# A change to a kernel

A Trainium2 kernel in raw Bass. Each change is traced through the code before it is run; then its result is given, and at the end why.

## The inputs

From the reference program:

~~~python
D_MODEL = 1024
BATCH = 1
SEQ = 512
DEPTH = 1
GRID_W = 64
CTX_LEN = 256
N_DA_HEADS = 4
DA_HEAD_DIM = 64
DA_V_DIM = 2 * DA_HEAD_DIM
QK_WIDTH = N_DA_HEADS * 2 * DA_HEAD_DIM
ATTN_WIDTH = N_DA_HEADS * DA_V_DIM
N_FOURIER_GROUPS = 4
FOURIER_GROUP_DIM = 128
FOURIER_WIDTH = N_FOURIER_GROUPS * FOURIER_GROUP_DIM
MIX_WIDTH = ATTN_WIDTH + FOURIER_WIDTH
IN_PROJ_WIDTH = 2 * QK_WIDTH + ATTN_WIDTH + FOURIER_WIDTH
ROPE_THETA = 10000.0
ROPE_AXIS_DIM = DA_HEAD_DIM // 2
Q_BLOCK = 128
N_GROUPS = 4
EXPERTS_PER_GROUP = 8
N_EXPERTS = N_GROUPS * EXPERTS_PER_GROUP
TOP_K = 2
D_EXPERT = 512
MOE_BLOCK = 128
N_MOD = 6
EPS = 1e-6
SB_HEADS = 8
SB_HEAD_DIM = 64
SB_WIDTH = SB_HEADS * SB_HEAD_DIM
SB_BLOCK = 128
GDN_HEADS = 4
GDN_HEAD_DIM = 128
GDN_WIDTH = GDN_HEADS * GDN_HEAD_DIM
GDN_CHUNK = 64
CONV_K = 4
SPLIT_SIZES = (3 * SB_WIDTH, SB_WIDTH, 3 * GDN_WIDTH, GDN_WIDTH, GDN_HEADS, GDN_HEADS, D_MODEL, D_MODEL)
_drawn_inputs = setup_inputs
def setup_inputs(seed=0):
    out = dict(first_inputs(seed))
    for name, value in second_inputs(seed + 1).items():
        if name != "x":
            out[name + "_2"] = value
    return out
def setup_inputs(seed=0):
    import zlib
    import numpy as np
    out = dict(_drawn_inputs(seed))
    spreads = {}
    factors = {'g_mix_norm': 7.408,
     'g_ffn_norm': 3.528,
     'lambda_q1': 8.0,
     'lambda_k1': 8.0,
     'lambda_k2': 36.392,
     'g_subln': 8.0,
     'b_router_group': 8.0,
     'b_router_expert': 6.302}
    for name, (base, spread) in spreads.items():
        noise = np.random.default_rng([zlib.crc32(name.encode()), seed]).standard_normal(out[name].shape)
        drawn = base * np.exp(spread * noise) if base else spread * noise
        out[name] = __import__('jax').numpy.asarray(drawn.astype(out[name].dtype))
    for name, factor in factors.items():
        out[name] = (out[name] * factor).astype(out[name].dtype)
    return out
~~~

## The kernel

This version passes the check below. Parts that the changes do not touch are left out, as marked.

~~~python
import math
from contextlib import ExitStack
import concourse.bass as bass
from concourse import mybir
import numpy as np
F32 = mybir.dt.float32
I32 = mybir.dt.int32
U32 = mybir.dt.uint32
ALU = mybir.AluOpType
ACT = mybir.ActivationFunctionType
AX = mybir.AxisListType
P = 128
D = 1024
KD = D // P
S = 512
NT = S // P
CTX = 256
NC = CTX // P
NKEY = CTX + S
KT = NKEY // P
H = 4
HD = 64
EPS = 1e-6
NEXP, NGRP, EPG = 32, 4, 8
CAP = 64
ROUNDS = S // CAP
NO_TOKEN = 4096
RING = 6
BLK = 4096
HS = 8
CHUNK = 64
LAMBDA_INIT = 0.8 - 0.6 * math.exp(-0.3 * 0)
B_ADA0, B_F, B_V, B_Q, B_K = 0, 4, 5, 6, 7
B_ADA1, B_WOUT = 8, 16
B_MOE = 18
B_SECOND = B_MOE + 3 * NEXP
SECOND = ["q", "k", "v", "gate_s", "gk", "gv", "gq", "gate_g", "ms0", "w_branch_sb_2", "ms1", "mg0", "w_branch_gdn_2", "mg1"]
RING2 = 4
CLEARED = {"cs": 1, "qscale": 3, "qz": 5, "fill": 6, "xg": 9, "stage": 10, "wab": 11, "qs": 13, "state": 16}
BROADCAST = {"lambda": 1, "gt1": 3, "ffn": 11, "rbias": 12, "postb": 13}
def from_where(**counts):
    out, n = {}, 0
    for name, steps in counts.items():
        out[name] = n
        n += steps
    return out
RMS = from_where(rstd=1, orstd=H, rstd1=NT, rstd2=NT, rstd3=NT, ors2=1, frs=NT)
SMALL_EXP = from_where(c_exp=1, lambda_exp=1, router_exp=2, alog_exp=1, dt_ln=1, beta_exp=1, egc=1)
TENSOR_STEP = from_where(mod_turned=1, wcs_mm=1, logits_turned=1, ranks_mm=1, stage_turned=1, ab_mm=1, rows_turned=1)
VECTOR_STEP = from_where(modr_zero=1, silu_c=1, normed=NT + NC, lambda_sums=2, gains=2, wcs=2, chosen=1, flag=1, slots=1, row_numbers=1, prew=1, rows_zero=1, dt_abs=1, to_last=1)
def count_steps(kinds):
    out = {}
    for pair in range(2):
        for lv, group in kinds:
            for p in range(2):
                for kind in group:
                    key = (kind, 2 * pair + p) + ((lv,) if lv else ())
                    out[key] = len(out) + 1
    return out
SOLVE_MM = count_steps([(0, ["grow", "kk"]), (0, ["brow", "qk"]), (0, ["k", "v"]), (0, ["u0"])]
                       + [(lv, g) for lv in range(1, 6) for g in (["y"], ["t", "u"] if lv < 5 else ["u"])]
                       + [(0, ["u", "w"])])
SOLVE_DVE = count_steps([(0, ["dec", "egl", "half"]), (0, ["mt", "intra", "qe", "u0"]), (0, ["krhs", "kdec", "vrhs"]), (0, ["t0"])]
                        + [(lv, ["t", "u"] if lv < 5 else ["u"]) for lv in range(1, 6)] + [(0, ["w"])])
STICK_PLAN = []
# ... lines 66 to 113 left out
SQUARES = constants()["names"]
def program(nc, a, t, out, scratch):
    ctx = ExitStack()
    made = {}
    def sem(name):
        if name not in made:
            made[name] = ctx.enter_context(nc.semaphore(name))
        return made[name]
    with ctx:
        ring = ctx.enter_context(nc.sbuf_tensor("ring", [P, RING, BLK], F32))
        arena = ctx.enter_context(nc.sbuf_tensor("arena", [P, 28560], F32))
        ps = ctx.enter_context(nc.psum_tensor("ps", [P, 8, 512], F32))
        def at(word, *shape):
            n = math.prod(shape)
            v = arena[:, word:word + n]
            if len(shape) == 1:
                return v
            names = "abcd"[:len(shape)]
            return v.rearrange(f"p ({' '.join(names)}) -> p {' '.join(names)}",
                               **{x: n_ for x, n_ in zip(names[1:], shape[1:])})
        def bank(b, n=512):
            return ps[:, b, 0:n]
        def banks(b, n):
            return ps[:, b:b + -(-n // 512), :].rearrange("p a b -> p (a b)")[:, 0:n]
        def block(n):
            return ring[:, n % RING, :].rearrange("p (k n) -> p k n", k=KD)
        def block4(n):
            return ring[:, n % RING, :].rearrange("p (k n) -> p k n", k=4)
# ... lines 142 to 150 left out
        mix_att = at(11264, H, S)
        prT = at(13312, KT, P)
        ex = at(14080, 2, 2, NKEY)
        oh = at(17152, 256)
# ... lines 155 to 167 left out
        IDENT, ONES, ROT, COS, SIN, BEFORE = (sq[:, n, :] for n in range(6))
# ... lines 169 to 171 left out
        def col(n, w=1):
            return small[:, n:n + w]
# ... lines 174 to 207 left out
        def rv(word, *shape):
            n = math.prod(shape)
            return rt[:, word:word + n].rearrange("p (a b) -> p a b", b=shape[-1]) if len(shape) > 1 else rt[:, word:word + n]
        L = rv(0, NT, 36)
# ... lines 212 to 264 left out
        NEG_FROM, NEG_ONES, CAUSAL = (sq2[:, n, :] for n in range(3))
        JOIN = [sq2[:, 3 + n, :] for n in range(6)]
# ... lines 267 to 312 left out
        def cols(w, at_, n=512, pk=False):
            way = "(p k) n -> p k n" if pk else "(k p) n -> p k n"
            return w[:, at_:at_ + n].rearrange(way, p=P)
# ... lines 316 to 326 left out
        def second_weights():
            for name in SECOND:
                if name in COLS2:
                    yield cols(a["w_in_2"][0], COLS2[name])
                else:
                    yield a[name][0].rearrange("(k p) n -> p k n", p=P)
            for j in range(2):
                yield cols(a["w_out_2"][0], 512 * j)
        def expert_weights(e):
            one = bass.ds(e, 1)
            return (a["w_gate"][0, one].rearrange("a (k p) n -> p (a k) n", p=P),
                    a["w_up"][0, one].rearrange("a (k p) n -> p (a k) n", p=P),
                    a["w_down"][0, one].rearrange("a (k p) n -> p (a k) n", p=P))
        def oz(q):
            return rope.rearrange("p a b -> p (a b)")[:, q * P:(q + 1) * P]
        act_count = [0]
        def act_link(act, ins):
            act_count[0] += 1
            ins.then_inc(sem("act_chain"), 1)
            act.wait_ge(sem("act_chain"), act_count[0])
        def act_norm(act, n):
            act.wait_ge(sem("gss_mm"), n + 1)
            if n >= 2:
                act.wait_ge(sem("gnormed"), n - 1)
            act_link(act, nc.scalar.activation(cv[:, n % 2, :], bank(5 + n % 3), ACT.Ln, bias=eps))
            if n < H:
                nc.scalar.activation(cv[:, n % 2, :], cv[:, n % 2, :], ACT.Exp, scale=-0.5).then_inc(sem("gexp"), 1)
            else:
                nc.scalar.activation(cv[:, n % 2, :], cv[:, n % 2, :], ACT.Exp, scale=-0.5, bias=qscale).then_inc(sem("gexp"), 1)
        def act_prT(act, i):
            act.wait_ge(sem("pr_turned"), i + 1)
            if i >= 1:
                act.wait_ge(sem("o_mm"), i)
            nc.scalar.copy(prT.rearrange("p a b -> p (a b)"), banks(4, NKEY)).then_inc(sem("prT"), 1)
        def act_subln(act, h):
            act.wait_ge(sem("o_mm"), NT * (h + 1))
            for q in range(NT):
                act_link(act, nc.scalar.activation(oh[:, 0:P], ps[:, 6, q * P:(q + 1) * P], ACT.Square,
                                     accum_out=oss[:, q:q + 1]))
            act_link(act, nc.scalar.activation(oln, oss, ACT.Ln, scale=1.0 / P, bias=eps))
            nc.scalar.activation(orstd, oln, ACT.Exp, scale=-0.5).then_inc(sem("rms"), 1)
        @block_.sync
        def _(sp):
            def load(n, src):
                if n >= RING:
                    sp.wait_ge(sem("blocks_used"), n - RING + 1)
                dst = block(n) if src.shape[1] == KD else block4(n)
                sp.dma_start(dst, src).then_inc(sem(f"block_in_{n % RING}"), 16)
# ... lines 375 to 457 left out
            def pick(dst, w, k, u):
                nc.gpsimd.tensor_copy(dst[:, u, :], tabs[:, w, bass.ds(k, 1)].bitcast(U32)).then_inc(sem("rows_picked"), 1)
            def gather(u):
                pool.indirect_dma_start(out=xg[:, u, :], out_offset=None, in_=scratch["h2"],
                                        in_offset=bass.IndirectOffsetOnAxis(ap=ixr[:, u, :], axis=0),
                                        bounds_check=last_read, oob_is_err=False).then_inc(sem(f"xg_in_{u}"), 16)
            def scatter(u):
                pool.indirect_dma_start(out=scratch["y"], out_offset=bass.IndirectOffsetOnAxis(ap=ixw[:, u, :], axis=0),
                                        in_=ye[:, u, :], in_offset=None,
                                        bounds_check=last_write, oob_is_err=False).then_inc(sem(f"ye_out_{u}"), 16)
# ... lines 468 to 517 left out
            def later_queries(x, signal):
                nc.gpsimd.affine_select(out=x[:, 0:P], in_=x[:, 0:P], compare_op=ALU.is_gt, fill=0.0, base=0,
                                        pattern=[[1, P]], channel_multiplier=-1).then_inc(sem(signal), 1)
# ... lines 521 to 546 left out
            nc.gpsimd.memset(vO, 0.0).then_inc(sem("cleared"), 1)
            pool.wait_ge(sem("prow_in"), 16)
            nc.gpsimd.partition_broadcast(postb, prow[0:1, :], P).then_inc(sem("broadcast"), 1)
        @block_.scalar
        def _(act):
            act.dma_start(c2[:, 0, :], a["c"][0].rearrange("(p k) -> p k", k=KD)).then_inc(sem("c_in"), 16)
            act.dma_start(c2[:, 1, :], a["c_ctx"].rearrange("(p k) -> p k", k=KD)).then_inc(sem("c_in"), 16)
            act.dma_start(xc[:, 0:NT, :], a["x"][0].rearrange("(q p) n -> p q n", p=P)).then_inc(sem("x_in"), 16)
            act.dma_start(xc[:, NT:NT + NC, :], a["ctx"][0].rearrange("(q p) n -> p q n", p=P)).then_inc(sem("ctx_in"), 16)
            act.dma_start(sq, t["squares"][:, 0:6, :]).then_inc(sem("tables_in"), 16)
            act.wait_ge(sem("vector_step"), VECTOR_STEP["modr_zero"] + 1)
            b_ada = a["b_ada"].rearrange("o (r j n) -> (o j) r n", j=4, n=512)
            for m in range(2):
                act.dma_start(modr[m:P:32, :, :], b_ada).then_inc(sem("tables_in"), 16)
            act.dma_start(modr[2:2 + 33:32, 0, :], a["g_mix_norm"].rearrange("o (j n) -> (o j) n", n=512)).then_inc(sem("tables_in"), 16)
            for n, name in enumerate(("lambda_q1", "lambda_k1", "lambda_q2", "lambda_k2")):
                act.dma_start(lamv[0:1, n, :], a[name]).then_inc(sem("tables_in"), 16)
            act.dma_start(wf.rearrange("p (g d) -> p g d", g=H), a["w_fourier"][0].rearrange("g c d -> c g d")).then_inc(sem("tables_in"), 16)
            act.dma_start(rope, t["rope"]).then_inc(sem("more_tables_in"), 16)
            act.dma_start(gsub, a["g_subln"].rearrange("o d -> d o")).then_inc(sem("more_tables_in"), 16)
            act.dma_start(dft_seq, t["dft_seq"]).then_inc(sem("more_tables_in"), 16)
            act.wait_ge(sem("c_in"), 32)
            nc.scalar.activation(ce, c2.rearrange("p m k -> p (m k)"), ACT.Exp, scale=-1.0).then_inc(sem("small_exp"), 1)
            for n in range(NT + NC):
                act.wait_ge(sem("x_in" if n < NT else "ctx_in"), 16)
                act_link(act, nc.scalar.activation(banks(6, D), xc[:, n, :], ACT.Square, accum_out=ss[:, n:n + 1]))
            act.wait_ge(sem("cleared"), CLEARED["qscale"])
            act_link(act, nc.scalar.activation(lnss, ss, ACT.Ln, scale=1.0 / D, bias=eps))
            nc.scalar.activation(rstd, lnss, ACT.Exp, scale=-0.5).then_inc(sem("rms"), 1)
            act.wait_ge(sem("vector_step"), VECTOR_STEP["lambda_sums"] + 2)
            nc.scalar.activation(lame, lams, ACT.Exp).then_inc(sem("small_exp"), 1)
            act.wait_ge(sem("vector_step"), VECTOR_STEP["gains"] + 2)
            for k in range(KD):
                act.wait_ge(sem("ctx_turned"), k + 1)
                nc.scalar.activation(hcT[:, k, :], bank(5 + k % 3, CTX), ACT.Identity,
                                     scale=gain[:, 1, k:k + 1], bias=mhc[:, k // 4, k % 4, 1:2]).then_inc(sem("hcT"), 1)
            for n in range(2 * NT):
                act.wait_ge(sem("fcs_mm"), n + 1)
                nc.scalar.copy(fcs[:, n // 2, 2 * (n % 2):2 * (n % 2) + 2, :].rearrange("p a b -> p (a b)"), bank(4 + n % 2)).then_inc(sem("fcs"), 1)
            for n in range(KT):
                if n < KT - 1:
                    act.wait_ge(sem("v_mm"), n + 1)
                else:
                    act.wait_ge(sem("blocks_used"), B_V + 1)
                nc.scalar.copy(v[:, n, :], bank(6 + n % 2)).then_inc(sem("v"), 1)
            for n in range(2 * H):
                if n == H - 1:
                    act.wait_ge(sem("blocks_used"), B_Q + 1)
                else:
                    act.wait_ge(sem("qk_mm"), n + 1 if n < H else n)
                if n >= 2:
                    act.wait_ge(sem("rotary_mm"), n - 1)
                    act.wait_ge(sem("qcos"), n - 1)
                nc.scalar.activation(qraw[:, n % 2, :], bank(n % 2), ACT.Copy, scale=0.125 if n < H else 1.0).then_inc(sem("qraw"), 1)
                if n >= H:
                    if n < 2 * H - 1:
                        act.wait_ge(sem("kc_mm"), n - H + 1)
                    else:
                        act.wait_ge(sem("blocks_used"), B_K + 1)
                    nc.scalar.copy(kT[:, n - H, 0:CTX], bank(4 + n % 2, CTX)).then_inc(sem("kc"), 1)
            act.wait_ge(sem("mixf_mm"), H)
            act.dma_start(x1, a["x"][0].rearrange("(q p) n -> p q n", p=P)).then_inc(sem("x_again"), 16)
            for h in range(H):
                for q in range(NT):
                    i = h * NT + q
                    for m in range(2):
                        act.wait_ge(sem("score_max"), 2 * i + m + 1)
                        if i >= 2:
                            act.wait_ge(sem("pr_turned"), i - 1)
                        nc.scalar.activation(ex[:, i % 2, m, :], banks(2 * m, NKEY), ACT.Exp, bias=nmax[:, m:m + 1],
                                             accum_out=zsum[:, 2 * (i % 2) + m:2 * (i % 2) + m + 1]).then_inc(sem("exps"), 1)
                    if i >= 1:
                        act_prT(act, i - 1)
                    if q == 0 and h >= 1:
                        act_subln(act, h - 1)
            act_prT(act, H * NT - 1)
            act_subln(act, H - 1)
            act.wait_ge(sem("mixa"), H)
            act.dma_start(rowt[0:1, 0, :], a["g_ffn_norm"]).then_inc(sem("rows_in"), 16)
            act.dma_start(rowt[0:1, 1, :], a["g_final"].rearrange("(o n) -> o n", o=1)).then_inc(sem("rows_in"), 16)
            act.dma_start(wr[:, :, 0:NGRP], a["w_router_group"][0].rearrange("(k p) n -> p k n", p=P)).then_inc(sem("rows_in"), 16)
            act.dma_start(wr[:, :, NGRP:36], a["w_router_expert"][0].rearrange("(k p) n -> p k n", p=P)).then_inc(sem("rows_in"), 16)
            act.dma_start(rbias[0:1, 0:NGRP], a["b_router_group"]).then_inc(sem("rows_in"), 16)
            act.dma_start(rbias[0:1, NGRP:36], a["b_router_expert"]).then_inc(sem("rows_in"), 16)
            for q in range(NT):
                act.wait_ge(sem("x1_half"), NT + q + 1)
                act_link(act, nc.scalar.activation(banks(4, D), x1[:, q, :], ACT.Square, accum_out=ss[:, q:q + 1]))
                act_link(act, nc.scalar.activation(lnss[:, q:q + 1], ss[:, q:q + 1], ACT.Ln, scale=1.0 / D, bias=eps))
                nc.scalar.activation(rstd[:, q:q + 1], lnss[:, q:q + 1], ACT.Exp, scale=-0.5).then_inc(sem("rms"), 1)
            act.wait_ge(sem("broadcast"), BROADCAST["ffn"])
            act.dma_start(rcon, t["router"]).then_inc(sem("rcon_in"), 16)
            for q in range(NT):
                act.wait_ge(sem("h2"), q + 1)
                act.dma_start(scratch["h2"].rearrange("(q p c) n -> q p (c n)", q=NT, c=2)[q], h2[:, q, :]).then_inc(sem("h2_out"), 16)
                for z in range(2):
                    act.wait_ge(sem("h2_turned"), 2 * q + z + 1)
                    nc.scalar.copy(h2T[:, 4 * z:4 * z + 4, q * P:(q + 1) * P], bank(4 + z).rearrange("p (k n) -> p k n", k=4)).then_inc(sem("h2T"), 1)
                act.wait_ge(sem("logits_mm"), q + 1)
                nc.scalar.copy(lgT[0:36, q * P:(q + 1) * P], ps[0:36, 6, q * P:(q + 1) * P]).then_inc(sem("logitsT"), 1)
            act.wait_ge(sem("router_diff"), 1)
            nc.scalar.activation(dg, dg, ACT.Exp).then_inc(sem("small_exp"), 1)
            act.wait_ge(sem("router_diff"), 2)
            nc.scalar.activation(d2, d2, ACT.Exp).then_inc(sem("small_exp"), 1)
            for name in ("ye", "more_ye", "more_done"):
                act.sem_inc(sem(name), 1)
            with act.Fori(0, NEXP // 2) as i:
                for u in range(2):
                    act.wait_ge(sem("blocks_used"), 6 * i + (B_MOE + 3 * u + 1))
                    nc.scalar.activation(ge[:, 0, :], bank(2, 256), ACT.Exp, scale=-1.0).then_inc(sem("gate_exp"), 1)
                    act.wait_ge(sem("blocks_used"), 6 * i + (B_MOE + 3 * u + 3))
                    if u == 0:
                        act.wait_ge(sem("ye_out_0"), 16 * i + 16)
                    else:
                        act.wait_ge(sem("ye_out_1"), 16 * i + 16)
                    nc.scalar.copy(ye[:, u, :], bank(6)).then_inc(sem("ye"), 1)
            more = act.value_load(flag[0:1, 0:1], min_val=0, max_val=1)
            with act.If(more > 0):
                with act.Fori(0, (ROUNDS - 1) * NEXP) as n:
                    act.wait_ge(sem("more_gate"), n + 1)
                    nc.scalar.activation(ge[:, 0, :], bank(2, 256), ACT.Exp, scale=-1.0).then_inc(sem("gate_exp"), 1)
                    act.wait_ge(sem("more_done"), n + 2)
                    nc.scalar.copy(ye[:, 0, :], bank(6)).then_inc(sem("more_ye"), 1)
            for q in range(NT):
                act.wait_ge(sem("x2"), q + 1)
                act_link(act, nc.scalar.activation(banks(4, D), x1[:, q, :], ACT.Square, accum_out=ss[:, q:q + 1]))
                act_link(act, nc.scalar.activation(lnss[:, q:q + 1], ss[:, q:q + 1], ACT.Ln, scale=1.0 / D, bias=eps))
                nc.scalar.activation(rstd[:, q:q + 1], lnss[:, q:q + 1], ACT.Exp, scale=-0.5).then_inc(sem("rms"), 1)
            act.dma_start(sq2, t["squares"][:, 6:15, :]).then_inc(sem("sq2_in"), 16)
            act.wait_ge(sem("cleared"), CLEARED["stage"])
            act.dma_start(stage[0:48, :], a["conv_w_2"][0].rearrange("i (c p) -> (i c) p", p=P)).then_inc(sem("columns_in"), 16)
            act.dma_start(stage[48:56, :], a["pre_norm_w_2"].rearrange("o (k p) -> (o k) p", p=P)).then_inc(sem("columns_in"), 16)
            act.dma_start(dtb[0:4], a["dt_bias_2"].rearrange("o h -> h o")).then_inc(sem("columns_in"), 16)
            act.dma_start(alog[0:4], a["a_log_2"].rearrange("o h -> h o")).then_inc(sem("columns_in"), 16)
            act.dma_start(gnw, a["gdn_norm_w_2"].rearrange("o d -> d o")).then_inc(sem("columns_in"), 16)
            act.wait_ge(sem("cleared"), CLEARED["wab"])
            for n in range(2):
                c0 = COLS2["ab"] + H * n
                act.dma_start(wab[:, :, 32 * n:32 * n + H], a["w_in_2"][0, :, c0:c0 + H].rearrange("(k p) n -> p k n", p=P)).then_inc(sem("wab_in"), 16)
            for q in range(NT):
                act.wait_ge(sem("x3"), q + 1)
                act_link(act, nc.scalar.activation(banks(4, D), x1[:, q, :], ACT.Square, accum_out=ss3[:, q:q + 1]))
                act_link(act, nc.scalar.activation(ln3[:, q:q + 1], ss3[:, q:q + 1], ACT.Ln, scale=1.0 / D, bias=eps))
                nc.scalar.activation(rs3[:, q:q + 1], ln3[:, q:q + 1], ACT.Exp, scale=-0.5).then_inc(sem("rms"), 1)
            def second_wait(n, mm, first):
                if n % 4 == 3:
                    act.wait_ge(sem("blocks_used"), B_SECOND + first + n // 4 + 1)
                else:
                    act.wait_ge(sem(mm), n + 1 - (n + 1) // 4)
# ... lines 695 to 708 left out
            def act_z(h):
                for n, kb in enumerate(reversed(range(NT))):
                    act.wait_ge(sem("stick_mm"), 4 * h + n + 1)
                    act_link(act, nc.scalar.activation(ezz[kb], bank(kb, S - kb * P), ACT.Abs))
                    act_link(act, nc.scalar.activation(ezz[kb], ezz[kb], ACT.Exp, scale=-1.0))
                    nc.scalar.activation(ezz[kb], ezz[kb], ACT.Ln, bias=ONES[:, 0:1]).then_inc(sem("stick_ln"), 1)
            def act_suffix(h):
                if h:
                    act.wait_ge(sem("stick_o"), h)
                for n, kb in enumerate(reversed(range(NT))):
                    act.wait_ge(sem("stick_sum"), 4 * h + n + 1)
                    nc.scalar.activation(azz[kb], bank(kb, S - kb * P), ACT.Exp).then_inc(sem("stick_probs"), 1)
# ... lines 721 to 803 left out
        def _(pe):
            def arrived(n):
                pe.wait_ge(sem(f"block_in_{n % RING}"), 16 * (n // RING + 1))
            def used(ins):
                return ins.then_inc(sem("blocks_used"), 1)
            def ada_round(r, blk, b):
                for j in range(4):
                    arrived(blk + j)
                for k in range(KD):
                    for j in range(4):
                        mm = pe.matmul(ps[32 * j:32 * j + 32, b, :], cs[:, k, :], block(blk + j)[:, k, :],
                                       start=k == 0, stop=k == KD - 1)
                        if k == KD - 1:
                            used(mm)
# ... lines 818 to 847 left out
                mm.then_inc(sem("f_mm" if g < H - 1 else "blocks_used"), 1)
            pe.wait_ge(sem("fT"), H)
            pe.wait_ge(sem("hcT"), KD)
            for n in range(2 * NT):
                if n >= 2:
                    pe.wait_ge(sem("fcs"), n - 1)
                for g in range(2):
                    gg = 2 * (n % 2) + g
                    mm = pe.matmul(ps[:, 4 + n % 2, g * 256:(g + 1) * 256], fT[:, gg, n // 2 * P:(n // 2 + 1) * P],
                                   wcs[:, gg, :, :].rearrange("p a b -> p (a b)"), start=True, stop=True)
                mm.then_inc(sem("fcs_mm"), 1)
            arrived(B_V)
            for n in range(KT):
                if n >= 2:
                    pe.wait_ge(sem("v"), n - 1)
                src, o = (hcT, n) if n < NC else (hT, n - NC)
                for k in range(KD):
                    mm = pe.matmul(bank(6 + n % 2), src[:, k, o * P:(o + 1) * P], block(B_V)[:, k, :], start=k == 0, stop=k == KD - 1)
                mm.then_inc(sem("v_mm" if n < KT - 1 else "blocks_used"), 1)
            pe.wait_ge(sem("more_tables_in"), 48)
            pe.wait_ge(sem("fcs"), 2 * NT)
            for g in range(H):
                if g >= 2:
                    pe.wait_ge(sem("mixf"), g - 1)
                for z in range(2):
                    for n in range(NT):
                        mm = pe.matmul(bank(2 + g % 2), fcs[:, n, g, z * P:(z + 1) * P], dft_seq[:, z, n, :],
                                       start=z + n == 0, stop=z == 1 and n == NT - 1)
                mm.then_inc(sem("mixf_mm"), 1)
            pe.wait_ge(sem("more_tables_in"), 48)
            def rotate(n):
                pe.wait_ge(sem("qraw"), n + 1)
                pe.wait_ge(sem("mixf"), H)
                if n >= 2:
                    pe.wait_ge(sem("rotary_q"), {True: 2 * (n - 1), False: 2 * H + n - 1 - H}[n - 1 <= H])
                pe.matmul(bank(2 + n % 2), ROT, qraw[:, n % 2, :], start=True, stop=True).then_inc(sem("rotary_mm"), 1)
            for n in range(2 * H):
                blk = B_Q if n < H else B_K
                c = n % H
                arrived(blk)
                if n >= 2:
                    pe.wait_ge(sem("qraw"), n - 1)
                for k in range(KD):
                    mm = pe.matmul(bank(n % 2), block(blk)[:, k, c * P:(c + 1) * P], hT[:, k, :], start=k == 0, stop=k == KD - 1)
                mm.then_inc(sem("qk_mm" if n != H - 1 else "blocks_used"), 1)
                if n >= H:
                    if n >= H + 2:
                        pe.wait_ge(sem("kc"), n - H - 1)
                    for k in range(KD):
                        mm = pe.matmul(bank(4 + n % 2, CTX), block(blk)[:, k, c * P:(c + 1) * P], hcT[:, k, :], start=k == 0, stop=k == KD - 1)
                    mm.then_inc(sem("kc_mm" if n < 2 * H - 1 else "blocks_used"), 1)
                if n >= 1:
                    rotate(n - 1)
            rotate(2 * H - 1)
            pe.wait_ge(sem("v"), KT)
            ada_round(1, B_ADA1, 6)
            ada_round(2, B_ADA1 + 4, 7)
            pe.wait_ge(sem("rotary_q"), 3 * H)
            pe.wait_ge(sem("cleared"), CLEARED["qz"])
            pe.wait_ge(sem("kc"), H)
            def scores(i):
                h, q = divmod(i, NT)
                for m in range(2):
                    if i >= 1:
                        pe.wait_ge(sem("exps"), 2 * (i - 1) + m + 1)
                    lq = qz[:, h, m, q * P:(q + 1) * P]
                    pe.matmul(bank(2 * m), lq, kT[:, h, 0:512], start=True, stop=True)
                    pe.matmul(bank(2 * m + 1, NKEY - 512), lq, kT[:, h, 512:NKEY], start=True, stop=True).then_inc(sem("scores"), 1)
            def weigh(i):
                h, q = divmod(i, NT)
                pe.wait_ge(sem("weights"), i + 1)
                if i >= 1:
                    pe.wait_ge(sem("prT"), i)
                for k in range(KT):
                    mm = pe.transpose(banks(4, NKEY)[:, k * P:(k + 1) * P], ex[:, i % 2, 0, k * P:(k + 1) * P], IDENT)
                mm.then_inc(sem("pr_turned"), 1)
            def attend(i):
                h, q = divmod(i, NT)
                pe.wait_ge(sem("prT"), i + 1)
                if q == 0 and h >= 1:
                    pe.wait_ge(sem("o_normed"), NT * h)
                for k in range(KT):
                    mm = pe.matmul(ps[:, 6, q * P:(q + 1) * P], prT[:, k, :], v[:, k, h * P:(h + 1) * P],
                                   start=k == 0, stop=k == KT - 1)
                mm.then_inc(sem("o_mm"), 1)
            def turn_o(h):
                if h >= 1:
                    pe.wait_ge(sem("mixa"), h)
                for q in range(NT):
                    pe.wait_ge(sem("o_normed"), NT * h + q + 1)
                    mm = pe.transpose(ps[:, 7, q * P:(q + 1) * P], oz(q), IDENT)
                mm.then_inc(sem("o_turned"), 1)
            pe.wait_ge(sem("mod_rows"), 3)
            scores(0)
            for i in range(H * NT):
                if i + 1 < H * NT:
                    scores(i + 1)
                weigh(i)
                if i >= 1:
                    attend(i - 1)
                if i % NT == 2 and i > NT:
                    turn_o(i // NT - 1)
            attend(H * NT - 1)
            turn_o(H - 1)
            for n in range(2):
                arrived(B_WOUT + n)
                pe.wait_ge(sem("mixa"), H)
                for q in range(NT):
                    if n:
                        pe.wait_ge(sem("x1_half"), q + 1)
                    for k in range(KD):
                        src = mix_att if k < H else mix_fou
                        mm = pe.matmul(bank(q), src[:, k % H, q * P:(q + 1) * P], block(B_WOUT + n)[:, k, :], start=k == 0, stop=k == KD - 1)
                    mm.then_inc(sem("y1_mm" if q < NT - 1 else "blocks_used"), 1)
            pe.wait_ge(sem("rows_in"), 96)
            for q in range(NT):
                pe.wait_ge(sem("h2"), q + 1)
                for z in range(2):
                    if q == 0:
                        pe.wait_ge(sem("rms"), RMS["rstd1"] + NT)
                    else:
                        pe.wait_ge(sem("h2T"), 2 * q + z - 1)
                    for k in range(4):
                        mm = pe.transpose(ps[:, 4 + z, k * P:(k + 1) * P], h2[:, q, (4 * z + k) * P:(4 * z + k + 1) * P], IDENT)
                    mm.then_inc(sem("h2_turned"), 1)
                pe.wait_ge(sem("h2T"), 2 * q + 2)
                for k in range(KD):
                    mm = pe.matmul(ps[0:36, 6, q * P:(q + 1) * P], wr[:, k, :], h2T[:, k, q * P:(q + 1) * P], start=k == 0, stop=k == KD - 1)
                mm.then_inc(sem("logits_mm"), 1)
                pe.wait_ge(sem("logitsT"), q + 1)
                mm = pe.transpose(ps[:, 7, q * 36:q * 36 + 36], lgT[0:36, q * P:(q + 1) * P], IDENT[0:36, 0:36])
            mm.then_inc(sem("tensor_step"), 1)
            pe.wait_ge(sem("vector_step"), VECTOR_STEP["chosen"] + 1)
            pe.matmul(bank(0, P), BEFORE, As.rearrange("p a b -> p (a b)"), start=True, stop=False)
            pe.matmul(bank(0, P), ONES, pre[:, 0:NT, :].rearrange("p a b -> p (a b)"), start=False, stop=True)
            pe.matmul(bank(1, NEXP), ONES, pre[:, NT, :], start=True, stop=True).then_inc(sem("tensor_step"), 1)
            def turn_rows(u):
                for k in range(4):
                    mm = pe.transpose(ps[:, u, k * P:(k + 1) * P], xg[:, u, k * P:(k + 1) * P], IDENT)
                mm.then_inc(sem("xg_turned"), 1)
            def gate_up(u, wg, wu, signal_g, signal_u):
                for w, b, sg in ((wg, 2, signal_g), (wu, 3, signal_u)):
                    for k in range(KD):
                        for c in range(2):
                            mm = pe.matmul(ps[64 * c:64 * c + 64, b, 0:256], xeT[:, u, k % 4, 64 * (k // 4):64 * (k // 4) + 64],
                                           w[:, k, 256 * c:256 * c + 256], start=k == 0, stop=k == KD - 1)
                    mm.then_inc(sem(sg), 1)
            def turn_hidden(u):
                for b in range(2):
                    mm = pe.transpose(ps[:, 4, b * P:(b + 1) * P], he[:, u, b * P:(b + 1) * P], IDENT)
                mm.then_inc(sem("hidden_turned"), 1)
            def down(wd, signal):
                for k in range(4):
                    for c in range(2):
                        mm = pe.matmul(ps[64 * c:64 * c + 64, 6, :], heT[:, k % 2, 64 * (k // 2):64 * (k // 2) + 64],
                                       wd[:, k, 512 * c:512 * c + 512], start=k == 0, stop=k == 3)
                mm.then_inc(sem(signal), 1)
            pe.wait_ge(sem("vector_step"), VECTOR_STEP["slots"] + 1)
            pe.wait_ge(sem("xg_in_0"), 16)
            turn_rows(0)
            with pe.Fori(0, NEXP // 2) as i:
                for u in range(2):
                    for w in range(2):
                        pe.wait_ge(sem(f"block_in_{3 * u + w}"), 16 * i + 16 * (B_MOE // RING + 1))
                    pe.wait_ge(sem("xeT"), 2 * i + (u + 1))
                    gate_up(u, ring[:, 3 * u, :].rearrange("p (k n) -> p k n", k=KD),
                            ring[:, 3 * u + 1, :].rearrange("p (k n) -> p k n", k=KD), "blocks_used", "blocks_used")
                    pe.wait_ge(sem(f"xg_in_{1 - u}"), 16 * i + 16 * (u + 1))
                    turn_rows(1 - u)
                    pe.wait_ge(sem("hidden"), 2 * i + (u + 1))
                    turn_hidden(u)
                    pe.wait_ge(sem(f"block_in_{3 * u + 2}"), 16 * i + 16 * (B_MOE // RING + 1))
# ... lines 1020 to 1036 left out
            def here(m):
                pe.wait_ge(sem(f"block_in_{m % RING2}"), 16 * (B_SECOND // RING + m // RING2 + 1))
            def place2(m):
                return ring[:, m % RING2, :].rearrange("p (k n) -> p k n", k=KD)
# ... lines 1041 to 1051 left out
            def by_feature(w, c, b):
                for k in range(KD):
                    mm = pe.matmul(bank(b), w[:, k, c * P:(c + 1) * P], h3T[:, k, :], start=k == 0, stop=k == KD - 1)
                return mm
            def by_token(w, q, b):
                for k in range(KD):
                    mm = pe.matmul(bank(b), h3T[:, k, q * P:(q + 1) * P], w[:, k, :], start=k == 0, stop=k == KD - 1)
                return mm
# ... lines 1060 to 1076 left out
            def stick_scores(h):
                c = h // 2
                if h:
                    pe.wait_ge(sem("stick_probs"), 4 * h)
                for kb in reversed(range(NT)):
                    pe.matmul(bank(kb, S - kb * P), ks[:, c, kb * P:(kb + 1) * P], qs[:, h, kb * P:S], start=True, stop=True)\
                        .then_inc(sem("stick_mm"), 1)
            def stick_suffix(h):
                for kb in reversed(range(NT)):
                    pe.wait_ge(sem("sp_masked"), 4 * h + NT - kb)
                    for k2 in reversed(range(kb, NT)):
                        mm = pe.matmul(ps[:, kb, (k2 - kb) * P:S - kb * P], NEG_FROM if k2 == kb else NEG_ONES, spz[k2],
                                       start=False, stop=True, skip_group_check=True)
                    mm.then_inc(sem("stick_sum"), 1)
            def stick_attend(h):
                o = HD * (h % 2)
                if h >= 2 and h % 2 == 0:
                    pe.wait_ge(sem("osb"), h // 2)
                pe.wait_ge(sem("probs_masked"), 4 * h + NT)
# ... lines 1096 to 1251 left out
        def _(dve):
            count = [0]
            def link(ins):
                count[0] += 1
                ins.then_inc(sem("dve_chain"), 1)
                dve.wait_ge(sem("dve_chain"), count[0])
            nc.vector.memset(modr, 0.0).then_inc(sem("vector_step"), 1)
            dve.wait_ge(sem("small_exp"), SMALL_EXP["c_exp"] + 1)
            link(nc.vector.tensor_scalar(cden, ce, 1.0, None, ALU.add))
            link(nc.vector.reciprocal(ce, cden))
            dve.wait_ge(sem("cleared"), CLEARED["cs"])
            dve.wait_ge(sem("c_in"), 32)
            nc.vector.tensor_tensor(cs[:, :, 0:2].rearrange("p k m -> p m k"), c2, ce.rearrange("p (m k) -> p m k", m=2), ALU.mult)\
                .then_inc(sem("vector_step"), 1)
            dve.wait_ge(sem("rms"), RMS["rstd"] + 1)
            for n in range(NT + NC):
                nc.vector.tensor_scalar(xc[:, n, :], xc[:, n, :], rstd[:, n:n + 1], None, ALU.mult).then_inc(sem("vector_step"), 1)
            dve.wait_ge(sem("broadcast"), BROADCAST["lambda"])
            for n in range(2):
                nc.vector.tensor_tensor_reduce(lamp[:, n, :], lamb[:, 2 * n, :], lamb[:, 2 * n + 1, :], 1.0, 0.0, ALU.mult, ALU.add,
                                               lams[:, n:n + 1]).then_inc(sem("vector_step"), 1)
            dve.wait_ge(sem("small_exp"), SMALL_EXP["lambda_exp"] + 1)
            link(nc.vector.tensor_tensor(lam, lame[:, 1:2], lame[:, 0:1], ALU.subtract))
            link(nc.vector.tensor_scalar(lam, lam, -LAMBDA_INIT, None, ALU.add))
            dve.wait_ge(sem("more_tables_in"), 48)
            link(nc.vector.tensor_scalar(gsub8, gsub, 1.0 - LAMBDA_INIT, None, ALU.mult))
            dve.wait_ge(sem("blocks_used"), 4)
            dve.wait_ge(sem("tables_in"), 144)
            nc.vector.tensor_tensor(modr[:, 0, :], bank(0), modr[:, 0, :], ALU.add).then_inc(sem("mod_rows"), 1)
            dve.wait_ge(sem("tensor_step"), TENSOR_STEP["mod_turned"] + 1)
            link(nc.vector.tensor_copy(modc.rearrange("p a b -> p (a b)"), bank(1)))
            for m in range(2):
                nc.vector.scalar_tensor_tensor(out=gain[:, m, :].rearrange("p (j q) -> p j q", j=2), in0=mhc[:, 2:4, :, m], scalar=1.0,
                                               in1=mhc[:, 0:2, :, 2], op0=ALU.add, op1=ALU.mult).then_inc(sem("vector_step"), 1)
            dve.wait_ge(sem("tensor_step"), TENSOR_STEP["wcs_mm"] + 1)
            for z in range(2):
                nc.vector.tensor_copy(wcs[:, :, z, :], bank(2 + z).rearrange("p (g d) -> p g d", g=H)).then_inc(sem("vector_step"), 1)
            dve.wait_ge(sem("vector_step"), VECTOR_STEP["gains"] + 2)
            for k in range(KD):
                dve.wait_ge(sem("x_turned"), k + 1)
                nc.vector.tensor_scalar(hT[:, k, :], bank(2 + k % 3), gain[:, 0, k:k + 1], mhc[:, k // 4, k % 4, 0:1],
                                        ALU.mult, ALU.add).then_inc(sem("hT"), 1)
            for g in range(H):
                if g < H - 1:
                    dve.wait_ge(sem("f_mm"), g + 1)
                else:
                    dve.wait_ge(sem("blocks_used"), B_F + 1)
                nc.vector.tensor_copy(fT[:, g, :], bank(g % 2)).then_inc(sem("fT"), 1)
            for g in range(H):
                dve.wait_ge(sem("mixf_mm"), g + 1)
                nc.vector.tensor_copy(mix_fou[:, g, :], bank(2 + g % 2)).then_inc(sem("mixf"), 1)
            for n in range(2 * H):
                dve.wait_ge(sem("qraw"), n + 1)
                dve.wait_ge(sem("more_tables_in"), 48)
                nc.vector.tensor_tensor(qcos, qraw[:, n % 2, :], rope[:, 0, :], ALU.mult).then_inc(sem("qcos"), 1)
                dve.wait_ge(sem("rotary_mm"), n + 1)
                link(nc.vector.tensor_tensor(bank(2 + n % 2), bank(2 + n % 2), rope[:, 1, :], ALU.mult))
                if n < H:
                    for m in range(2):
                        o = slice(HD * m, HD * (m + 1))
                        last = nc.vector.tensor_tensor(qz[o, n, m, :], ps[o, 2 + n % 2, :], qcos[o, :], ALU.add)
                        last.then_inc(sem("rotary_q"), 1)
                else:
                    last = nc.vector.tensor_tensor(kT[:, n - H, CTX:NKEY], bank(2 + n % 2), qcos, ALU.add)
                    last.then_inc(sem("rotary_q"), 1)
                dve.wait_ge(sem("rotary_q"), 2 * (n + 1) if n < H else 2 * H + n + 1 - H)
            for r in (1, 2):
                dve.wait_ge(sem("blocks_used"), B_ADA1 + 4 * r)
                nc.vector.tensor_tensor(modr[:, r, :], bank(5 + r), modr[:, r, :], ALU.add).then_inc(sem("mod_rows"), 1)
            def maxima(i):
                for m in range(2):
                    dve.wait_ge(sem("scores"), 2 * i + m + 1)
                    if i >= 1:
                        dve.wait_ge(sem("exps"), 2 * (i - 1) + m + 1)
                    nc.vector.tensor_reduce(nmax[:, m:m + 1], banks(2 * m, NKEY), AX.X, ALU.max, negate=True).then_inc(sem("score_max"), 1)
            def combine(i):
                dve.wait_ge(sem("exps"), 2 * i + 2)
                if i >= 1:
                    dve.wait_ge(sem("map1_scaled"), i)
                link(nc.vector.reciprocal(rz, zsum[:, 2 * (i % 2):2 * (i % 2) + 2]))
                nc.vector.tensor_tensor(rz[:, 1:2], rz[:, 1:2], lam, ALU.mult).then_inc(sem("pr_scales"), 1)
                dve.wait_ge(sem("map1_scaled"), i + 1)
                nc.vector.scalar_tensor_tensor(out=ex[:, i % 2, 0, :], in0=ex[:, i % 2, 0, :], scalar=rz[:, 0:1],
                                               in1=ex[:, i % 2, 1, :], op0=ALU.mult, op1=ALU.add).then_inc(sem("weights"), 1)
                dve.wait_ge(sem("weights"), i + 1)
            def norm_o(h):
                dve.wait_ge(sem("rms"), RMS["orstd"] + h + 1)
                if h >= 1:
                    dve.wait_ge(sem("o_turned"), h)
                for q in range(NT):
                    nc.vector.tensor_scalar(oz(q), ps[:, 6, q * P:(q + 1) * P], orstd[:, q:q + 1], None, ALU.mult)\
                        .then_inc(sem("o_normed"), 1)
            def mix_o(h):
                dve.wait_ge(sem("o_turned"), h + 1)
                nc.vector.tensor_scalar(mix_att[:, h, :], bank(7), gsub8, None, ALU.mult).then_inc(sem("mixa"), 1)
            for i in range(H * NT):
                maxima(i)
                if i >= 1:
                    combine(i - 1)
                if i % NT == 1 and i > NT:
                    norm_o(i // NT - 1)
                if i % NT == 3 and i > NT:
                    mix_o(i // NT - 1)
            combine(H * NT - 1)
            norm_o(H - 1)
            mix_o(H - 1)
            dve.wait_ge(sem("broadcast"), BROADCAST["gt1"])
            dve.wait_ge(sem("x_again"), 16)
            for n in range(2):
                for q in range(NT):
                    if q < NT - 1:
                        dve.wait_ge(sem("y1_mm"), 3 * n + q + 1)
                    else:
                        dve.wait_ge(sem("blocks_used"), B_WOUT + n + 1)
                    half = slice(512 * n, 512 * n + 512)
                    link(nc.vector.tensor_tensor(bank(q), bank(q), gt1b[:, half], ALU.mult))
                    nc.vector.tensor_tensor(x1[:, q, half], x1[:, q, half], bank(q), ALU.add).then_inc(sem("x1_half"), 1)
            dve.wait_ge(sem("broadcast"), BROADCAST["ffn"])
            link(nc.vector.scalar_tensor_tensor(out=gsb, in0=gsb, scalar=1.0, in1=gffb, op0=ALU.add, op1=ALU.mult))
            for q in range(NT):
                dve.wait_ge(sem("rms"), RMS["rstd1"] + q + 1)
                link(nc.vector.scalar_tensor_tensor(out=h2[:, q, :], in0=x1[:, q, :], scalar=rstd[:, q:q + 1], in1=gsb,
                                                    op0=ALU.mult, op1=ALU.mult))
                nc.vector.tensor_tensor(h2[:, q, :], h2[:, q, :], sh2b, ALU.add).then_inc(sem("h2"), 1)
            def over(v, n):
                return v.unsqueeze(len(v.shape)).to_broadcast(list(v.shape) + [n])
            tt = nc.vector.tensor_tensor
            dve.wait_ge(sem("tensor_step"), TENSOR_STEP["logits_turned"] + 1)
            dve.wait_ge(sem("broadcast"), BROADCAST["rbias"])
            dve.wait_ge(sem("rcon_in"), 16)
            exp_no = rcon[:, 0:1, :].to_broadcast([P, NT, NEXP])
            grp_no = rcon[:, 1:2, 0:NGRP].to_broadcast([P, NT, NGRP])
            link(tt(L, ps[:, 7, 0:NT * 36].rearrange("p (q n) -> p q n", q=NT), rbias.unsqueeze(1).to_broadcast([P, NT, 36]), ALU.add))
            G, E_ = L[:, :, 0:NGRP], L[:, :, NGRP:36]
            link(nc.vector.tensor_reduce(gm, G, AX.X, ALU.max))
            tt(dg, G, over(gm, NGRP), ALU.subtract).then_inc(sem("router_diff"), 1)
            link(tt(ogr, G, over(gm, NGRP), ALU.is_equal))
            link(nc.vector.scalar_tensor_tensor(out=cg, in0=ogr, scalar=-99.0, in1=grp_no, op0=ALU.mult, op1=ALU.add))
            link(nc.vector.tensor_reduce(gi, cg, AX.X, ALU.min))
            link(tt(ogr, cg, over(gi, NGRP), ALU.is_equal))
            link(nc.vector.tensor_scalar(pen, ogr, -1.0, 1e30, ALU.add, ALU.mult))
            link(tt(Em.rearrange("p q (g e) -> p q g e", g=NGRP), E_.rearrange("p q (g e) -> p q g e", g=NGRP), over(pen, EPG), ALU.add))
            for O, m in ((O1, m1), (O2, m2)):
                link(nc.vector.tensor_reduce(m, Em, AX.X, ALU.max))
                link(tt(O, Em, over(m, NEXP), ALU.is_equal))
                link(nc.vector.scalar_tensor_tensor(out=Ec, in0=O, scalar=-99.0, in1=exp_no, op0=ALU.mult, op1=ALU.add))
                link(nc.vector.tensor_reduce(i1, Ec, AX.X, ALU.min))
                link(tt(O, Ec, over(i1, NEXP), ALU.is_equal))
                if O is O1:
                    link(nc.vector.scalar_tensor_tensor(out=Em, in0=O1, scalar=-3e30, in1=Em, op0=ALU.mult, op1=ALU.add))
            link(tt(As, O1, O2, ALU.add))
            link(nc.vector.memset(pre[:, 0, :], 0.0))
            for q in range(NT):
                link(tt(pre[:, q + 1, :], pre[:, q, :], As[:, q, :], ALU.add))
            nc.vector.memset(i2, 0.0).then_inc(sem("vector_step"), 1)
            dve.wait_ge(sem("small_exp"), SMALL_EXP["router_exp"] + 1)
            link(nc.vector.tensor_reduce(gs, dg, AX.X, ALU.add))
            link(nc.vector.reciprocal(pg, gs))
            tt(d2, m2, m1, ALU.subtract).then_inc(sem("router_diff"), 1)
            dve.wait_ge(sem("small_exp"), SMALL_EXP["router_exp"] + 2)
            link(nc.vector.tensor_scalar(den2, d2, 1.0, None, ALU.add))
            link(nc.vector.reciprocal(r2, den2))
            link(tt(wgt[:, 0, :], pg, r2, ALU.mult))
            link(tt(wgt[:, 1, :], wgt[:, 0, :], d2, ALU.mult))
            dve.wait_ge(sem("tensor_step"), TENSOR_STEP["ranks_mm"] + 1)
            link(nc.vector.tensor_copy(Rk, bank(0, P).rearrange("p (q e) -> p q e", q=NT)))
            for k, O in enumerate((O1, O2)):
                link(tt(tmpR, Rk, O, ALU.mult))
                link(nc.vector.tensor_reduce(rk[:, k, :], tmpR, AX.X, ALU.add))
                link(tt(tmpR, exp_no, O, ALU.mult))
                link(nc.vector.tensor_reduce(ek[:, k, :], tmpR, AX.X, ALU.add))
            link(nc.vector.tensor_copy(rki, rk.rearrange("p a b -> p (a b)")))
            link(nc.vector.tensor_copy(eki, ek.rearrange("p a b -> p (a b)")))
            link(nc.vector.tensor_scalar(lo, rki, CAP - 1, 8, ALU.bitwise_and, ALU.logical_shift_left))
            link(nc.vector.tensor_scalar(hi, rki, 6, 5, ALU.logical_shift_right, ALU.logical_shift_left))
# ... lines 1427 to 1438 left out
            def rows_out(u):
                nc.vector.tensor_copy(xeT[:, u, :, :].rearrange("p a b -> p (a b)"), bank(u)).then_inc(sem("xeT"), 1)
            def hidden(u, chain):
                nc.vector.tensor_scalar(ge[:, 1, :], ge[:, 0, :], 1.0, None, ALU.add).then_inc(sem("silu_steps"), 1)
                dve.wait_ge(sem("silu_steps"), chain + 1)
                nc.vector.reciprocal(ge[:, 2, :], ge[:, 1, :]).then_inc(sem("silu_steps"), 1)
                dve.wait_ge(sem("silu_steps"), chain + 2)
                nc.vector.tensor_tensor(ge[:, 3, :], ge[:, 2, :], bank(2, 256), ALU.mult).then_inc(sem("silu_steps"), 1)
                dve.wait_ge(sem("silu_steps"), chain + 3)
            def hidden_out(u):
                nc.vector.tensor_tensor(he[:, u, :], ge[:, 3, :], bank(3, 256), ALU.mult).then_inc(sem("hidden"), 1)
            def hidden_turned(u):
                nc.vector.tensor_copy(heT.rearrange("p a b -> p (a b)"), bank(4, 256)).then_inc(sem("heT"), 1)
# ... lines 1452 to 1490 left out
            def dve_z(h):
                for n, kb in enumerate(reversed(range(NT))):
                    dve.wait_ge(sem("stick_ln"), 4 * h + n + 1)
                    nc.vector.scalar_tensor_tensor(out=spz[kb], in0=bank(kb, S - kb * P), scalar=0.0, in1=ezz[kb],
                                                   op0=ALU.max, op1=ALU.add).then_inc(sem("stick_sp"), 1)
# ... lines 1496 to 1531 left out
            def dve_attend(h):
                if h % 2:
                    dve.wait_ge(sem("stick_o"), h + 1)
                    tt(osb[:, h // 2, :], osb[:, h // 2, :], bank(4), ALU.mult).then_inc(sem("osb"), 1)
# ... lines 1536 to 1574 left out
            def tiles(x):
                return x.rearrange("p (q n) -> p q n", q=NT)
            def by_row(x):
                return x.to_broadcast([P, NT, P])
# ... lines 1579 to 1679 left out
def kernel(**inputs):
# ... lines 1681 to 1686 left out
    for held, views, prefix in ((inputs, a, "in_"), (tables, t, "table_")):
        for name, value in held.items():
            value = np.ascontiguousarray(value)
            arrays[prefix + name] = value
            views[name] = nc.dram_tensor(prefix + name, value.shape, F32, kind="ExternalInput").ap()
    out = nc.dram_tensor("out", (1, S, D), F32, kind="ExternalOutput").ap()
    scratch = {
        "h2": nc.dram_tensor("experts_inputs", (2 * S, D // 2), F32, kind="Internal").ap(),
        "y": nc.dram_tensor("experts_results", (4 * S, D // 2), F32, kind="Internal").ap(),
        "table": nc.dram_tensor("slots", (CAP * ROUNDS * NEXP, 1), U32, kind="Internal").ap(),
# ... lines 1697 to 1701 left out
~~~

## The check

Each version is built for the chip and then run in the instruction-level simulator with its race detector on. The run must end, and the outputs must be finite and agree with the reference within bounds. A version can fail by a data race, a semaphore race, a deadlock, NaN or inf, wrong values, a read of memory that it has not written, or a refusal by the build. The simulator fills memory that was never written with NaN and refuses most reads of bytes that still belong to an earlier tile.

## Change 1, to the kernel above

~~~diff
--- before.py
+++ after.py
@@ -617,7 +617,7 @@
                                              accum_out=zsum[:, 2 * (i % 2) + m:2 * (i % 2) + m + 1]).then_inc(sem("exps"), 1)
                     if i >= 1:
                         act_prT(act, i - 1)
-                    if q == 0 and h >= 1:
+                    if q == 2 and h >= 1:
                         act_subln(act, h - 1)
             act_prT(act, H * NT - 1)
             act_subln(act, H - 1)
@@ -916,8 +916,6 @@
             def weigh(i):
                 h, q = divmod(i, NT)
                 pe.wait_ge(sem("weights"), i + 1)
-                if i >= 1:
-                    pe.wait_ge(sem("prT"), i)
                 for k in range(KT):
                     mm = pe.transpose(banks(4, NKEY)[:, k * P:(k + 1) * P], ex[:, i % 2, 0, k * P:(k + 1) * P], IDENT)
                 mm.then_inc(sem("pr_turned"), 1)
@@ -939,12 +937,13 @@
                 mm.then_inc(sem("o_turned"), 1)
             pe.wait_ge(sem("mod_rows"), 3)
             scores(0)
+            scores(1)
             for i in range(H * NT):
-                if i + 1 < H * NT:
-                    scores(i + 1)
-                weigh(i)
+                if i + 2 < H * NT:
+                    scores(i + 2)
                 if i >= 1:
                     attend(i - 1)
+                weigh(i)
                 if i % NT == 2 and i > NT:
                     turn_o(i // NT - 1)
             attend(H * NT - 1)
@@ -1324,12 +1323,13 @@
                     if i >= 1:
                         dve.wait_ge(sem("exps"), 2 * (i - 1) + m + 1)
                     nc.vector.tensor_reduce(nmax[:, m:m + 1], banks(2 * m, NKEY), AX.X, ALU.max, negate=True).then_inc(sem("score_max"), 1)
-            def combine(i):
+            def scales(i):
                 dve.wait_ge(sem("exps"), 2 * i + 2)
                 if i >= 1:
                     dve.wait_ge(sem("map1_scaled"), i)
                 link(nc.vector.reciprocal(rz, zsum[:, 2 * (i % 2):2 * (i % 2) + 2]))
                 nc.vector.tensor_tensor(rz[:, 1:2], rz[:, 1:2], lam, ALU.mult).then_inc(sem("pr_scales"), 1)
+            def combine(i):
                 dve.wait_ge(sem("map1_scaled"), i + 1)
                 nc.vector.scalar_tensor_tensor(out=ex[:, i % 2, 0, :], in0=ex[:, i % 2, 0, :], scalar=rz[:, 0:1],
                                                in1=ex[:, i % 2, 1, :], op0=ALU.mult, op1=ALU.add).then_inc(sem("weights"), 1)
@@ -1344,15 +1344,17 @@
             def mix_o(h):
                 dve.wait_ge(sem("o_turned"), h + 1)
                 nc.vector.tensor_scalar(mix_att[:, h, :], bank(7), gsub8, None, ALU.mult).then_inc(sem("mixa"), 1)
+            maxima(0)
+            maxima(1)
             for i in range(H * NT):
-                maxima(i)
-                if i >= 1:
-                    combine(i - 1)
+                scales(i)
+                if i + 2 < H * NT:
+                    maxima(i + 2)
+                combine(i)
                 if i % NT == 1 and i > NT:
                     norm_o(i // NT - 1)
                 if i % NT == 3 and i > NT:
                     mix_o(i // NT - 1)
-            combine(H * NT - 1)
             norm_o(H - 1)
             mix_o(H - 1)
             dve.wait_ge(sem("broadcast"), BROADCAST["gt1"])
~~~

### Trace

1. The hunks in order.
   - ACT: `act_subln(act, h - 1)` moves from `q == 0` to `q == 2`. It touches bank 6, `oh`, `oss`, `orstd`, and semaphores `o_mm` and `rms`.
   - PE `weigh`: `pe.wait_ge(sem("prT"), i)` is removed. It concerns banks 4 and 5.
   - PE loop: `scores(1)` is issued ahead, the loop issues `scores(i + 2)`, and `attend(i - 1)` now precedes `weigh(i)`. It touches banks 0-3, 4-5 and 6, and semaphores `exps`, `scores`, `prT`, `o_mm`, `pr_turned`.
   - DVE: `combine` splits into `scales` (`rz`, `zsum`, `pr_scales`) and `combine` (`ex`, `weights`).
   - DVE loop: `maxima(0)` and `maxima(1)` come first, then each trip runs `scales(i)`, `maxima(i + 2)`, `combine(i)`, then `norm_o` or `mix_o`. The trailing `combine(H * NT - 1)` is dropped.

2. Removed wait: can `weigh(i)` overwrite banks 4-5 while ACT still copies them to `prT`? `attend(i - 1)` now stands immediately before it and holds `pe.wait_ge(sem("prT"), i + 1)` with its own index i-1, so PE has waited for `prT >= i`. For i=1 that is prT >= 1, for i=15 it is 15. For i=0 neither version waits, and the earlier `kc >= H` wait covers the bank 4-5 copies. The order is kept by that line in `attend`.

3. Banks 0-3 with scores two ahead. `scores(i+2)` for map m waits `exps >= 2(i+1)+m+1`, meaning the exponential of step i+1, map m, has completed. That exponential waited for `score_max >= 2(i+1)+m+1`, so the DVE read had also finished. For `scores(1)` the numbers are exps 1 and 2. Maps 0 and 1 use banks 0-1 and 2-3, so they do not share a bank. The score writes have no unordered reader.

4. `nmax` and `zsum`. `maxima(i+2)` waits for the same `exps` count before it overwrites `nmax[:, m]`, so the old bias has been read. `zsum` slot i%2 is next written by the exponential of i+2, which needs `score_max` from `maxima(i+2)`. On the DVE that comes after `scales(i)`, whose reciprocal is under `link`, so it is complete. Both small buffers stay ordered.

5. `rz` and `ex`. `scales(i)` overwrites `rz` after `combine(i-1)`, which ends in `dve.wait_ge(sem("weights"), i + 1)` (its own i), and after `map1_scaled >= i`. `combine(i)` reads `rz[:, 0:1]`, complete by `link`. The exponential of i+2 rewrites `ex[:, i % 2]` only with `pr_turned >= i+1`, which is `weigh(i)` done. The Pool lines that raise `map1_scaled` are left out; their count of one per step is taken from the waits.

6. First trips, for progress. DVE runs maxima(0) after scores(0). ACT runs exps(0), giving exps=2. PE completes scores(1), DVE maxima(1) gives score_max=4, ACT exps(1) gives exps=4. ACT then waits in `act_prT(0)` for pr_turned >= 1. PE trip 0 issues scores(2) on exps 3 and 4, then weigh(0) waits weights >= 1. DVE does scales(0), maxima(2) and combine(0), so weights=1. pr_turned becomes 1, ACT makes prT=1, and PE trip 1 goes on through scores(3), attend(0), weigh(1). ACT's exps(2) needs pr_turned >= 1 and score_max up to 6, both present. The look-ahead itself moves.

7. A middle trip, where h changes: who lets attend(4) through? In `attend(4)`, h=1 and q=0, so `pe.wait_ge(sem("o_normed"), NT * h)` asks for o_normed >= 4. attend(4) is issued in PE trip 5, now after scores(7) and before weigh(5). The only printed increments of `o_normed` are in `norm_o`, four per call, and the first call, `norm_o(0)`, is in DVE trip 5 after `combine(5)`.

8. What does `norm_o(0)` wait for? `rms >= RMS["orstd"] + 0 + 1`. In `RMS`, `rstd=1` comes first, so orstd is 1 and the wait is rms >= 2. One increment came from the first `rstd`. The second is at the end of `act_subln(act, 0)`.

9. When does ACT reach `act_subln(act, 0)`? The condition is now `q == 2 and h >= 1`, so first at h=1, q=2, i=6. Within that trip, ACT first issues exps(6), then `act_prT(act, 5)`, then the subln. `act_prT(5)` waits `pr_turned >= 6`. Each `weigh` adds one, so six requires weigh(5).

10. Is weigh(5) reachable before attend(4) passes? PE trip 5 reads scores(7), attend(4), weigh(5), and a wait on the PE queue holds everything issued behind it. So weigh(5) stands behind o_normed >= 4. The ring is:
    - PE attend(4) waits for o_normed 4 from DVE norm_o(0).
    - norm_o(0) waits for rms 2 from ACT act_subln(0).
    - act_subln(0) is behind act_prT(5), which waits for pr_turned 6.
    - pr_turned 6 comes from PE weigh(5), behind attend(4).

11. Could timing or another increment break the ring? ACT's later `rms` increments are behind the same point in its stream. `pr_turned` is raised only in `weigh`. Before the change, weigh(5) preceded attend(4) on PE, and the subln was at ACT i=4, needing pr_turned only up to 4 and o_mm only up to 4, so neither edge existed. Even the state before the stop is reachable: scores(7) needs exps(6), which needs score_max 14 from maxima(6) in DVE trip 4 and pr_turned >= 5 from weigh(4), all present. Then combine(5) completes and DVE stops in norm_o(0), with ACT in act_prT(5) and PE in attend(4).

12. Remaining places. `turn_o(0)` at trip 6 and `mix_o(0)` at trip 7 lie behind the ring. The last trips are counted properly: combine(15) runs inside the loop and scores(15) is issued at i=13. The new operands are the old ones, so their legality is unchanged.

13. Weighing: the buffer reuse before trip 5 is ordered by the waits in steps 2-5, so no race precedes the stop. The ring in step 10 depends only on program order and semaphore counts, so every schedule meets it. The forecast is a deadlock in the second head's first attend, with o_normed at 0, rms at 1 and pr_turned at 5.

Verdict before the run: it deadlocks (chance of passing: 2 in 100).

### Result

The version deadlocked.

~~~text
DeadlockException: Deadlock detected!
simulate(): machine quiescent with 56 timeline(s) still parked — deadlock:
  core 0 I-120: parked on SemWait { wait: SyncWait { sync_type: semaphore, id: 106, ant_name: Some("blocks_used"), wait_mode: sem_ge_reg, wait_value: None, wait_reg: Some("SP_tmp_117") }, receive_overhead_ns: 0 }
  core 0 I-235: parked on SemWait { wait: SyncWait { sync_type: semaphore, id: 116, ant_name: Some("pr_scales"), wait_mode: sem_ge_imm, wait_value: Some(7), wait_reg: None }, receive_overhead_ns: 35 }
  core 0 I-2404: parked on SemWait { wait: SyncWait { sync_type: semaphore, id: 225, ant_name: Some("o_normed"), wait_mode: sem_ge_imm, wait_value: Some(4), wait_reg: None }, receive_overhead_ns: 29 }
[cut]
~~~

## Trying a fix

Step 10 found this ring. The message's o_normed wait for 4 is attend(4) on PE; its pr_scales wait for 7 is likely Pool's, after scales(5); the rest is cut. Subln must precede act_prT(5), yet follow exps(5), which scores(6), ahead of attend(3), needs: only q == 1 fits.

~~~diff
--- before.py
+++ after.py
@@ -618,5 +618,5 @@
                     if i >= 1:
                         act_prT(act, i - 1)
-                    if q == 2 and h >= 1:
+                    if q == 1 and h >= 1:
                         act_subln(act, h - 1)
             act_prT(act, H * NT - 1)
~~~

At i=5 ACT needs only pr_turned 5 and o_mm 4, both raised in PE trip 4. Then rms reaches 2, norm_o(0) raises o_normed to 4, and attend(4) and weigh(5) follow. Heads 1 and 2 repeat this at i=9 and 13; the tail keeps its order. Bank 6 stays guarded by o_mm and o_normed. The remaining risk is a left-out Pool wait, or a race that the stop hid. Chance of passing: 91 in 100.

The patched version passed the check.

The run confirms, in the simulator, that subln at `q == 1` cures the deadlock. "only q == 1 fits" is false: by the printed waits, a call at `q == 2` ahead of `act_prT` also fits. "ACT needs only pr_turned 5 and o_mm 4" leaves out `score_max` up to 12. The Pool reading rests on left-out lines. The subln's delay shrinks from two steps to one; the look-ahead stays.

## Why change 1 failed

The rule comes from the code: a wait holds what its engine issues behind it. Before the change, `weigh(5)` stood ahead of `attend(4)` on PE and the subln came at ACT's i=4, so no ring could close. A chip would hang too; the Trainium skill's page on debugging hangs lists an unsatisfiable set of semaphore waits as a cause. Not run on a chip.

The trace in hindsight. The forecast was right, and steps 7 to 10 decided it. Step 5 rested on left-out Pool lines for `map1_scaled`, taken as one per step. The pass of the patched version, which keeps every other line of the change, agrees with that count and with the reuse checks in steps 2 to 5, for the simulator only. The trace named no second fault, and none showed.

To carry over. When a software pipeline is reordered on one engine, follow each wait, the rare ones such as the once-per-head `o_normed` in `attend` included, back through every producer's program order, and check that no producer sits behind a wait for work now queued after the waiting instruction.
